# Two-layer conditioned encoder: mLSTM block, forgetting-attention block, squared-ReLU MLPs

A Trainium2 kernel in Tile, and a series of changes to it. Each change is traced through the code, then its result is given.

The residual stream is eight SBUF tiles `xt[j]` of 128 features by 512 tokens, and most weight matmuls split each operand into a high and a low F32R part and add three products in PSUM. Layer 0 runs an mLSTM with four heads, layer 1 a forgetting attention with sixteen heads in eight pairs, and each layer ends in an MLP worked through in four chunks. PSUM is shared out by tag, with four banks for `"A"`, three for `"B"` and one for `"C"`; most activation tiles take one of 37 slots of tag `"g"`, and narrow temporaries take one of eight slots of tag `"t"`. Modulation work after layer 0's first shift and scale waits in `fill` and is let in by `tick` and `need`. The scheduler derives the waits from tile accesses, and `pin` keeps chosen TensorE instructions at their place in the program.

## The inputs

The reference program's inputs, by name, type and shape:

~~~text
x: float32 [1, 512, 1024]
c: float32 [1, 1024]
ada_w: float32 [2, 1024, 6144]
ada_b: float32 [2, 6144]
a_w_in: float32 [1, 1024, 3080]
a_b_i: float32 [1, 4]
a_b_f: float32 [1, 4]
a_head_gain: float32 [1, 4, 256]
a_w_out: float32 [1, 1024, 1024]
kv_gain: float32 [1024]
b_w_kv: float32 [1024, 2064]
b_fg_bias: float32 [16]
b_w_q: float32 [1, 1024, 1024]
b_w_out: float32 [1, 1024, 1024]
mlp_w1: float32 [2, 1024, 4096]
mlp_w2: float32 [2, 4096, 1024]
final_gain: float32 [1024]
~~~

## The kernel

This version passes the check below.

~~~python
from contextlib import ExitStack
import concourse.bass as bass
import concourse.tile as tile
from concourse import mybir
from concourse._compat import with_exitstack
from concourse.masks import make_identity
F32 = mybir.dt.float32
F32R = mybir.dt.float32r
AF = mybir.ActivationFunctionType
ALU = mybir.AluOpType
AX = mybir.AxisListType
P = 128
D = 1024
S = 512
NJ = D // P
NT = S // P
EPS = 1e-6
HA, DQK, DV = 4, 128, 256
HB, DH = 16, 64
QSCALE = DQK ** -0.5
KSCALE = DH ** -0.5
POS = 1.0e30
VW = 2 * (DV + 2)
FILL = [(2, 2, 2, 2)] * 6 + [(0, 1, 1, 1), (1, 1, 1, 0)]
MID = 5
RATES = (1.0, 1.0, 1.0, 2.8, 1.05)
C_ADAB, C_HG, C_KV, C_FG, C_C, C_GA, C_GB = 0, 96, 104, 112, 120, 128, 129
N_COLS = 130
SH1, SC1, G1, SH2, SC2, G2 = range(6)
FULL = slice(0, S)
HALF = [slice(0, 256), slice(256, 512)]
@with_exitstack
def tile_encoder(ctx: ExitStack, tc, x, cols, sel, adaw0, adaw, win, wga, woa, wkv, wgb, wq, wob, w1, w2, out):
    nc = tc.nc
    outs = (out[0].rearrange("(p j n) -> p j n", p=P, j=NJ), out[1].rearrange("(t p c) -> t p c", t=2, p=P))
    mm = nc.tensor.matmul
    pin = tc.keep_in_program_order
    act = nc.scalar.activation
    dve = nc.vector
    stt = nc.vector.scalar_tensor_tensor
    const = ctx.enter_context(tc.tile_pool(name="const", bufs=1))
    xp = ctx.enter_context(tc.tile_pool(name="xp", bufs=NJ))
    wrp = ctx.enter_context(tc.tile_pool(name="wrp", bufs=3))
    wlp = ctx.enter_context(tc.tile_pool(name="wlp", bufs=5))
    whp = ctx.enter_context(tc.tile_pool(name="whp", bufs=5))
    vp = ctx.enter_context(tc.tile_pool(name="vp", bufs=NT))
    gw = ctx.enter_context(tc.tile_pool(name="gw", bufs=2))
    pad = ctx.enter_context(tc.tile_pool(name="pad", bufs=1))
    gp = ctx.enter_context(tc.tile_pool(name="gp", bufs=37))
    sm = ctx.enter_context(tc.tile_pool(name="sm", bufs=12))
    pp = ctx.enter_context(tc.tile_pool(name="pp", bufs=1, space=bass.MemoryType.PSUM))
    pad.tile([P, 32], F32, name="pad")
    cnt = [0]
    def nm(s):
        cnt[0] += 1
        return f"{s}_{cnt[0]}"
    def slot(dt=F32, n=S, name="g", tag="g"):
        if tag == "g":
            return gp.tile([P, S], dt, name=nm(name), tag="g")[:, :n]
        return gp.tile([P, S], dt, name=nm(name), tag=tag, bufs=8)[:, :n]
    def temp(name="t"):
        return gp.tile([P, 256], F32, name=nm(name), tag="t", bufs=8)
    def small(n, name="s"):
        return sm.tile([P, 16], F32, name=nm(name), tag="s")[:, :n]
    turn = [0]
    def bank(name, tag):
        return pp.tile([P, S], F32, name=nm(name), tag=tag, bufs={"A": 4, "B": 3, "C": 1}[tag])
    def flip():
        turn[0] ^= 1
        return ("AAAA", "BBBC")[turn[0]]
    nc.scalar.preload_act_table_set("natural_log_exp_and_others")
    col = const.tile([P, N_COLS], F32, name="col")
    nc.sync.dma_start(col, cols)
    xt = [xp.tile([P, S], F32, name=f"x{j}", tag="x") for j in range(NJ)]
    def colv(i, n=1, p0=0, p1=P):
        return col[p0:p1, i:i + n]
    cond = const.tile([P, NJ], F32, name="cond")
    act(cond, colv(C_C, NJ), AF.Exp, scale=-1.0)
    dve.tensor_scalar(cond, cond, 1.0, None, ALU.add)
    dve.reciprocal(cond, cond)
    dve.tensor_tensor(cond, cond, colv(C_C, NJ), op=ALU.mult)
    condb = slot(n=32 * NJ, name="condb").rearrange("p (j o) -> p j o", o=32)
    dve.tensor_copy(condb, cond.rearrange("p (j o) -> p j o", o=1).broadcast_to([P, NJ, 32]))
    ident = const.tile([P, P], F32, name="ident")
    make_identity(nc, ident)
    ones_d = const.tile([P, P], F32, name="ones_d")
    nc.gpsimd.memset(ones_d, 1.0 / D)
    ones32 = const.tile([P, 32], F32, name="ones32")
    nc.gpsimd.memset(ones32, 1.0)
    eps = const.tile([P, 1], F32, name="eps")
    nc.gpsimd.memset(eps, EPS)
    one = const.tile([P, 1], F32, name="one")
    nc.gpsimd.memset(one, 1.0)
    mod = [const.tile([P, 48], F32, name=f"mod{l}") for l in range(2)]
    omsc = [const.tile([P, 16], F32, name=f"omsc{l}") for l in range(2)]
    def modc(l, v, j):
        return mod[l][:, 8 * v + j:8 * v + j + 1]
    def raw_unit(ap):
        r = wrp.tile([P, 2, S], F32, name=nm("raw"), tag="raw")
        nc.sync.dma_start(r.rearrange("p a b -> p (a b)"), ap)
        return r
    def split(dst_hi, dst_lo, src):
        nc.scalar.copy(dst_hi, src)
        dve.tensor_tensor(dst_lo, src, dst_hi.bitcast(F32), op=ALU.subtract)
    def unit(ap, quiet=False):
        r = raw_unit(ap)
        lo = wlp.tile([P, 2, S], F32R, name=nm("wlo"), tag="wlo")
        hi = whp.tile([P, 2, S], F32R, name=nm("whi"), tag="whi")
        split(hi, lo, r)
        if not quiet:
            tick()
        return hi, lo
    def ada_rows(ps, n=P):
        rows = slot(name="adarow")[0:n]
        nc.scalar.copy(rows, ps[0:n])
        return rows
    def ada_cols(rows, n=P):
        tp = bank("adaT", "C")
        for b in range(4):
            nc.tensor.transpose(tp[:, b * n:(b + 1) * n], rows[:, b * P:(b + 1) * P], ident[0:n, 0:n])
        return tp
    def ada_load(q):
        u = [slot(name="u", tag=("kt", "qt")[q % 2]) for _ in range(NJ)]
        for k in range(NJ):
            nc.sync.dma_start(u[k], adaw0[q, k // 2, :, k % 2 * S:k % 2 * S + S])
        if q:
            return u
        return [[u[4 * e + k // 2][:, HALF[k % 2]] for k in range(NJ)] for e in range(2)]
    def ada_rows_first(u):
        n = u[0].shape[1]
        ps = bank("ada", "C")
        for k in (3, 0, 1, 2, 7, 4, 5, 6):
            c = 32 * (k % 4)
            pin(mm(ps[c:c + 32, :n], condb[:, k, :], u[k], start=k < 4, stop=k >= 4))
        rows = slot(name="adarow", n=n)
        nc.scalar.copy(rows, ps[:, :n])
        return rows
    def ada_first(j, rows):
        nj = rows.shape[1] // 256
        tp = bank("adaT", "C")
        for b in range(2 * nj):
            pin(nc.tensor.transpose(tp[:, b * P:(b + 1) * P], rows[:, b * P:(b + 1) * P], ident))
        t = small(2 * nj, "adat")
        dve.tensor_reduce(t, tp[:, :2 * nj * P].rearrange("p (b c) -> p b c", c=P)[:, :, 0:P:32], axis=AX.X, op=ALU.add)
        dve.tensor_tensor(mod[0][:, j:j + nj], t[:, 0::2], colv(C_ADAB + j, nj), op=ALU.add)
        stt(omsc[0][:, j:j + nj], t[:, 1::2], 1.0, colv(C_ADAB + 8 + j, nj), op0=ALU.add, op1=ALU.add)
    fill = []
    def ada_dve(l, vs):
        acc, st = {}, {}
        ng = 2 * len(vs)
        n = 32 * ng
        def step(g, kp):
            if kp == 0:
                acc[g] = gp.tile([P, S], F32, name=nm("adaacc"), tag="acc", bufs=4)
            q = 2 * (6 * l + vs[0] - 2) + g
            for kk in range(2):
                k = 2 * kp + kk
                u = wrp.tile([P, S], F32, name=nm("araw"), tag="araw", bufs=2)
                nc.sync.dma_start(u, adaw[q // 4, q % 4, kp, :, kk * S:kk * S + S])
                if k == 0:
                    dve.tensor_scalar(acc[g], u, cond[:, k:k + 1], None, ALU.mult)
                else:
                    stt(acc[g], u, cond[:, k:k + 1], acc[g], op0=ALU.mult, op1=ALU.add)
        def rows():
            ps = bank("ada", "C")
            last = mm(ps[n - 32:n, :], ones32, acc[ng - 1], start=True, stop=True)
            with tc.issue_after(last.ins):
                for g in range(ng - 1):
                    mm(ps[32 * g:32 * g + 32, :], ones32, acc[g], start=True, stop=True)
            st["rows"] = ada_rows(ps, n)
        def finish():
            tp = ada_cols(st["rows"], n)
            o = 8 * vs[0]
            dve.tensor_tensor(
                mod[l][:, o:o + 4 * ng].rearrange("p (c b) -> p c b", b=4),
                tp[:, 0:4 * n].rearrange("p (b q) -> p q b", q=n)[:, 0:n:32, :],
                colv(C_ADAB + 48 * l + o, 4 * ng).rearrange("p (c b) -> p c b", b=4), op=ALU.add)
            for v in vs:
                if v in (SC1, SC2):
                    o = 8 * (v // 3)
                    dve.tensor_scalar(omsc[l][:, o:o + 8], mod[l][:, 8 * v:8 * v + 8], 1.0, None, ALU.add)
        for g in range(ng):
            for kp in range(4):
                fill.append((l, vs[0], lambda g=g, kp=kp: step(g, kp), False))
        fill.append((l, vs[0], rows, True))
        fill.append((l, vs[0], finish, True))
    rate = [0.0, 0.0]
    held = [""]
    def tick():
        rate[1] += rate[0]
        while rate[1] >= 1.0 and fill and not (fill[0][3] and "C" in held[0]):
            rate[1] -= 1.0
            fill.pop(0)[2]()
    def need(l, v):
        while fill and fill[0][:2] <= (l, v):
            fill.pop(0)[2]()
    def squares(js, sl, acc=None, add=None):
        new = temp if sl.stop - sl.start <= 256 else slot
        for j in js:
            sq = new(name="sq")
            act(sq, xt[j][:, sl], AF.Square)
            if acc is None:
                acc = sq
            else:
                (add or dve).tensor_tensor(acc, acc, sq, op=ALU.add)
        return acc
    def rstd(sl, accs, r=None, put=lambda i: i):
        n = sl.stop - sl.start
        ps = bank("ms", "C")
        for i, acc in enumerate(accs):
            put(mm(ps[:, :n], ones_d, acc, start=i == 0, stop=i == len(accs) - 1))
        r = r if r is not None else (temp if n <= 256 else slot)(name="rstd")
        act(r, ps[:, :n], AF.Ln, bias=eps)
        act(r, r, AF.Exp, scale=-0.5)
        return r
    low = {}
    def squares_low():
        low["acc"] = squares(range(4), FULL, add=nc.gpsimd)
    def rstd_half(i, r=None, last=8):
        accs = [squares(range(4, last), HALF[i], low["acc"][:, HALF[i]])]
        if last < 8:
            accs.append(squares(range(last, 8), HALF[i]))
        return rstd(HALF[i], accs, r)
    def modulated(l, vsh, osc, r, sl, hi, lo, js=range(NJ)):
        n = sl.stop - sl.start
        new = temp if n <= 256 else slot
        for j in js:
            w = new(name="w")
            stt(w, xt[j][:, sl], omsc[l][:, osc + j:osc + j + 1], r, op0=ALU.mult, op1=ALU.mult)
            sh = modc(l, vsh, j)
            act(hi[j][:, sl], w, AF.Identity, bias=sh)
            stt(lo[j][:, sl], w, sh, hi[j][:, sl].bitcast(F32), op0=ALU.add, op1=ALU.subtract)
    def prod3(us, ps, k, m, sl, rhi, rlo, put=lambda i: i):
        wh, wl = us[k // 2]
        kk = k % 2
        c = slice(m * P, (m + 1) * P)
        put(mm(ps[:, sl], wh[:, kk, c], rlo[k][:, sl], start=k == 0, stop=False))
        put(mm(ps[:, sl], wl[:, kk, c], rhi[k][:, sl], start=False, stop=False))
        put(mm(ps[:, sl], wh[:, kk, c], rhi[k][:, sl], start=False, stop=k == NJ - 1))
    def gemm_a(aps, rhi, rlo, evac, halves=False, tag=None, between=None, us=None, mid=None, pre=None):
        us = us or (pre["us"] if pre else [])
        def step(ps, k, m, sl):
            prod3(us, ps, k, m, sl, rhi, rlo)
        sl = HALF[0] if halves else FULL
        tg = tag or flip()
        if mid:
            tg = tg.replace("C", "A")
        held[0] = tg
        ps = [pre["ps"][m] if pre and m in pre["ps"] else bank("ga", tg[m]) for m in range(4)]
        for k in range(NJ):
            if mid and k == MID:
                mid()
            if len(us) <= k // 2:
                us.append(unit(aps[k // 2], mid is not None))
            for m in range(4):
                if not (pre and m in pre["ps"] and k < pre["k"]):
                    step(ps[m], k, m, sl)
        for m in range(4):
            evac(m, ps[m], sl)
        if between:
            between()
        if halves:
            sl = HALF[1]
            tg = tag or flip()
            if mid:
                tg = {"BBBC": "BBBA", "AAAA": "AAAB"}[tg]
            if between:
                for m in range(4):
                    p = bank("ga", tg[m])
                    for k in range(NJ):
                        step(p, k, m, sl)
                    evac(m, p, sl)
            else:
                ps = [bank("ga", tg[m]) for m in range(4)]
                for k in range(NJ):
                    for m in range(4):
                        step(ps[m], k, m, sl)
                for m in range(4):
                    evac(m, ps[m], sl)
    def gemm_b(aps, lhi, llo, evac, halves=False, tag=None, mid=None):
        tg = tag or flip()
        if mid:
            tg = tg.replace("C", "A")
        held[0] = tg
        us = []
        for ts in ((0, 1), (2, 3)) if halves else (range(NT),):
            ps = {t: bank("gb", tg[t]) for t in ts}
            for k in range(NJ):
                if mid and k == MID and ts[0] == 0:
                    mid()
                if len(us) <= k // 2:
                    us.append(unit(aps[k // 2]))
                wh, wl = us[k // 2]
                kk = k % 2
                for t in ts:
                    c = slice(t * P, (t + 1) * P)
                    mm(ps[t], lhi[k][:, c], wl[:, kk], start=k == 0, stop=False)
                    mm(ps[t], llo[k][:, c], wh[:, kk], start=False, stop=False)
                    mm(ps[t], lhi[k][:, c], wh[:, kk], start=False, stop=k == NJ - 1)
            for t in ts:
                evac(t, ps[t])
    def gate_weights(wg, groups):
        G = whp.tile([P, NJ, P], F32R, name=nm("G"), tag="whi")
        nc.gpsimd.memset(G.bitcast(F32), 0.0)
        n = wg.shape[2]
        gr = gw.tile([P, NJ, 16], F32, name=nm("gr"), tag="gr")[:, :, :n]
        nc.sync.dma_start(gr, wg)
        for (c0, c1, o) in groups:
            nc.scalar.copy(G[:, :, o:o + c1 - c0], gr[:, :, c0:c1])
            dve.tensor_tensor(G[:, :, 64 + o:64 + o + c1 - c0], gr[:, :, c0:c1],
                              G[:, :, o:o + c1 - c0].bitcast(F32), op=ALU.subtract)
        return G
    def gates(G, rhi, rlo):
        ps = bank("gate", "B")
        for k in range(NJ):
            mm(ps, G[:, k], rlo[k], start=k == 0, stop=False)
            mm(ps, G[:, k], rhi[k], start=False, stop=k == NJ - 1)
        lo = slot(name="glo")
        nc.scalar.copy(lo[0:64], ps[64:128])
        return ps, lo
    def neg_logf_cumsum(z, n):
        a = slot(name="az")[0:n]
        act(a, z, AF.Abs)
        act(a, a, AF.Exp, scale=-1.0)
        act(a, a, AF.Ln, bias=one[0:n])
        b = slot(name="bz")[0:n]
        act(b, z, AF.Relu, scale=-1.0)
        dve.tensor_tensor(a, a, b, op=ALU.add)
        G = slot(name="G")[0:n]
        on = slot(name="on")[0:n]
        dve.memset(on, 1.0)
        dve.tensor_tensor_scan(G, on, a, 0.0, op0=ALU.mult, op1=ALU.add)
        return G, on
    def out_proj(l, w, yh, yl, between, pre=None):
        for gi in range(2):
            def ev(m, ps, sl, gi=gi):
                j = 4 * gi + m
                stt(xt[j][:, sl], ps[:, sl], modc(l, G1, j), xt[j][:, sl], op0=ALU.mult, op1=ALU.add)
            gemm_a([w[gi, i] for i in range(4)], yh, yl, ev, halves=gi == 1, between=between if gi == 1 else None,
                   pre=None if gi else pre)
            if gi == 0:
                squares_low()
    def mlstm(l, hhi, hlo, G0, qps, kpre, between):
        qh, ql, kh, kl = [], [], [], []
        def ev_q(m, ps, sl):
            qh.append(slot(F32R, name="qh", tag="qt"))
            ql.append(slot(F32R, name="ql", tag="qt"))
            act(qh[m], ps, AF.Copy, scale=QSCALE)
            stt(ql[m], ps, QSCALE, qh[m].bitcast(F32), op0=ALU.mult, op1=ALU.subtract)
        def ev_k(m, ps, sl):
            kh.append(slot(F32R, name="kh", tag="kt"))
            kl.append(slot(F32R, name="kl", tag="kt"))
            split(kh[m], kl[m], ps)
        for m in range(4):
            ev_q(m, qps[m], FULL)
        psg, glo = gates(G0, hhi, hlo)
        zz = slot(name="zz")
        stt(zz[0:64], psg[0:64], colv(C_GA, 1, 0, 64), glo[0:64], op0=ALU.add, op1=ALU.add)
        G, on = neg_logf_cumsum(zz[32:36], 4)
        pk = slot(name="pk")
        dve.memset(pk[0:64], 0.0)
        g = pk[0:4]
        dve.tensor_tensor(g, zz[0:4], G, op=ALU.add)
        M = slot(name="M")[0:4]
        dve.tensor_tensor_scan(M, on[0:4], g, 0.0, op0=ALU.mult, op1=ALU.max)
        e = slot(name="e")[0:4]
        dve.tensor_tensor(e, G, M, op=ALU.subtract)
        act(pk[32:36], e, AF.Exp)
        mr = slot(F32R, name="mr")
        dve.memset(mr[0:64].bitcast(F32), 0.0)
        nc.scalar.copy(mr[0:4], M)
        dve.tensor_tensor(mr[32:36], M, mr[0:4].bitcast(F32), op=ALU.subtract)
        tp = bank("gT", "C")
        for t in range(NT):
            nc.tensor.transpose(tp[:, t * 64:(t + 1) * 64], pk[0:64, t * P:(t + 1) * P], ident[0:64, 0:64])
        gc = const.tile([P, NT, 64], F32, name="gc")
        nc.scalar.copy(gc.rearrange("p t c -> p (t c)"), tp[:, :NT * 64])
        gemm_a([win[1, i] for i in range(4)], hhi, hlo, ev_k, tag="BBAA", pre=kpre)
        rate[0] = RATES[1]
        vh, vl, sig = {}, {}, {}
        def ev_v(c):
            def f(t, ps):
                a = vp.tile([P, VW], F32R, name=nm("vh"), tag="v").rearrange("p (h d) -> p h d", h=2)
                b = slot(F32R, name="vl").rearrange("p (h d) -> p h d", h=2)
                vh[t, c], vl[t, c] = a, b
                split(a[:, :, :DV], b, ps.rearrange("p (h d) -> p h d", h=2))
                nc.gpsimd.affine_select(a[:, :, DV:DV + 2], a[:, :, 0:2].bitcast(F32), pattern=[[0, 2], [0, 2]],
                                        compare_op=ALU.is_gt, fill=1.0, base=-1, channel_multiplier=0)
            return f
        def ev_o(c):
            def f(t, ps):
                a, s = slot(name="oa"), slot(name="os")
                act(a, ps, AF.Abs)
                dve.tensor_scalar(s, ps, 0.0, None, ALU.min)
                act(a, a, AF.Exp, scale=-1.0)
                act(a, a, AF.Ln, bias=one)
                dve.tensor_tensor(s, s, a, op=ALU.subtract)
                act(s, s, AF.Exp)
                sig[t, c] = s
            return f
        A = {}
        def scores(h):
            mb = bank("mb", "C")
            mm(mb, selr[:, h], mr[0:64], start=True, stop=True)
            for grp in ((0,), (1,), (2, 3)):
                ps = bank("sT", "B")
                W = slot(name="W")
                o = 0
                offs = []
                for j in grp:
                    n = S - j * P
                    ks = slice(j * P, (j + 1) * P)
                    q = slice(j * P, S)
                    mm(ps[:, o:o + n], kh[h][:, ks], ql[h][:, q], start=True, stop=False)
                    mm(ps[:, o:o + n], kl[h][:, ks], qh[h][:, q], start=False, stop=False)
                    mm(ps[:, o:o + n], kh[h][:, ks], qh[h][:, q], start=False, stop=True)
                    act(W[:, o:o + n], mb[:, q], AF.Exp, bias=gc[:, j, h:h + 1], scale=-1.0)
                    nc.gpsimd.affine_select(W[:, o:o + P], W[:, o:o + P], pattern=[[1, P]],
                                            compare_op=ALU.is_ge, fill=0.0, base=0, channel_multiplier=-1)
                    offs.append((j, o))
                    o += n
                dve.tensor_tensor(W[:, :o], ps[:, :o], W[:, :o], op=ALU.mult)
                ah, al = slot(F32R, name="ah"), slot(F32R, name="al")
                split(ah[:, :o], al[:, :o], W[:, :o])
                for j, oo in offs:
                    A[h, j] = (ah, al, oo)
        def mix(h):
            c, hh = h // 2, h % 2
            Dn = small(NT, "Dn")
            sq = small(NT, "ss")
            for i in range(NT):
                ps = bank("num", "B")
                n = DV + 2
                for j in range(i + 1):
                    ah, al, o = A[h, j]
                    b = slice(o + (i - j) * P, o + (i - j + 1) * P)
                    mm(ps[:, :n], al[:, b], vh[j, c][:, hh], start=j == 0, stop=False)
                    mm(ps[:, :DV], ah[:, b], vl[j, c][:, hh], start=False, stop=False)
                    mm(ps[:, :n], ah[:, b], vh[j, c][:, hh], start=False, stop=j == i)
                d = slice(hh * DV, (hh + 1) * DV)
                junk = temp(name="junk")
                act(junk, ps[:, :DV], AF.Square, accum_out=sq[:, i:i + 1])
                act(Dn[:, i:i + 1], ps[:, DV:DV + 1], AF.Abs)
                dve.tensor_tensor(sig[i, c][:, d], ps[:, :DV], sig[i, c][:, d], op=ALU.mult)
            dve.tensor_tensor(Dn, Dn, gc[:, :, 32 + h], op=ALU.max)
            dve.reciprocal(Dn, Dn)
            dve.tensor_tensor(sq, sq, Dn, op=ALU.mult)
            dve.tensor_tensor(sq, sq, Dn, op=ALU.mult)
            act(sq, sq, AF.Ln, scale=1.0 / DV, bias=eps)
            act(sq, sq, AF.Exp, scale=-0.5)
            dve.tensor_tensor(sq, sq, Dn, op=ALU.mult)
            for i in range(NT):
                d = slice(hh * DV, (hh + 1) * DV)
                dve.tensor_scalar(sig[i, c][:, d], sig[i, c][:, d], sq[:, i:i + 1], None, ALU.mult)
        yh, yl = [None] * NJ, [None] * NJ
        def ytrans(h):
            for f in range(2 * h, 2 * h + 2):
                ps = bank("yT", "C")
                b = slice((f % 4) * P, (f % 4 + 1) * P)
                for i in range(NT):
                    nc.tensor.transpose(ps[:, i * P:(i + 1) * P], sig[i, h // 2][:, b], ident)
                gn = colv(C_HG + f)
                yh[f], yl[f] = slot(F32R, name="yh", tag="kt"), slot(F32R, name="yl", tag="qt")
                act(yh[f], ps, AF.Copy, scale=gn)
                stt(yl[f], ps, gn, yh[f].bitcast(F32), op0=ALU.mult, op1=ALU.subtract)
        def vg(c):
            gemm_b([win[2 + c, i] for i in range(4)], hhi, hlo, ev_v(c), tag="AAAA", halves=c == 1)
        def og(c):
            gemm_b([win[4 + c, i] for i in range(4)], hhi, hlo, ev_o(c), tag="AAAA")
        vg(0)
        scores(0)
        scores(1)
        og(0)
        mix(0)
        scores(2)
        mix(1)
        scores(3)
        og(1)
        ytrans(0)
        ytrans(1)
        vg(1)
        mix(2)
        mix(3)
        ytrans(2)
        ytrans(3)
        need(l, G1)
        rate[0] = RATES[2]
        out_proj(l, woa, yh, yl, between)
    def fox(l, khi, klo, rs, mid, between):
        V = {}
        def ev_v(c):
            def f(t, ps):
                V[t, c] = slot(name="V")
                nc.scalar.copy(V[t, c], ps)
            return f
        gemm_b([wkv[2, i] for i in range(4)], khi, klo, ev_v(0), halves=True, mid=mid)
        gemm_b([wkv[3, i] for i in range(4)], khi, klo, ev_v(1))
        psg, glo = gates(gate_weights(wgb, [(0, 16, 0)]), khi, klo)
        zz = slot(name="zz")
        stt(zz[0:16], psg[0:16], colv(C_GB, 1, 0, 16), glo[0:16], op0=ALU.add, op1=ALU.add)
        G, _ = neg_logf_cumsum(zz[0:16], 16)
        Gh, Gl = slot(F32R, name="Gh"), slot(F32R, name="Gl")
        split(Gh[0:16], Gl[0:16], G)
        mask = slot(name="mask")
        nc.gpsimd.memset(mask, 0.0)
        nc.gpsimd.affine_select(mask[:, S - P:], mask[:, S - P:], pattern=[[-1, P]], compare_op=ALU.is_ge, fill=POS, base=0, channel_multiplier=1)
        oh, ol = [None] * NJ, [None] * NJ
        KF, K1, Q1 = {}, {}, {}
        def ev_k(c):
            def f(m, ps, sl):
                KF[4 * c + m] = slot(name="kf")
                nc.scalar.copy(KF[4 * c + m], ps)
            return f
        hhi, hlo = pairs("h")
        for sl, r in zip(HALF, rs):
            modulated(l, SH1, 0, r, sl, hhi, hlo)
        for c in range(2):
            gemm_a([wkv[c, i] for i in range(4)], khi, klo, ev_k(c))
        def halves(a):
            return slice(64 * a, 64 * a + 64), slice(64 - 64 * a, 128 - 64 * a)
        K2 = [[slot(F32R, name="k2", tag="kt") for _ in range(2)] for _ in range(2)]
        Q2 = [[slot(F32R, name="q2", tag="qt") for _ in range(2)] for _ in range(2)]
        for b in range(2):
            for a in range(2):
                oth = halves(a)[1]
                dve.memset(K2[b][a][oth].bitcast(F32), 0.0)
                dve.memset(Q2[b][a][oth].bitcast(F32), -1.0)
        def kprep(pr, a):
            own, oth = halves(a)
            h = 2 * pr + a
            k1, k2 = slot(F32R, name="k1", tag="kt"), K2[pr % 2][a]
            nc.scalar.copy(k1[own], KF[pr][own])
            nc.sync.dma_start(k1[oth].bitcast(F32), k1[own].bitcast(F32))
            nc.gpsimd.tensor_tensor(k2[own], KF[pr][own], k1[own].bitcast(F32), op=ALU.subtract)
            o = oth.start
            nc.sync.dma_start(k2[o:o + 1].bitcast(F32), Gh[h:h + 1].bitcast(F32))
            nc.sync.dma_start(k2[o + 1:o + 2].bitcast(F32), Gl[h:h + 1].bitcast(F32))
            K1[h] = k1
        def qproj(pr):
            st = {}
            def prod(k):
                if k == 0:
                    st["w"] = [w.rearrange("p a b -> p (a b)").rearrange("p (k m) -> p k m", m=P) for w in unit(wq[pr])]
                    st["ps"] = bank("q", "B" if pr == 1 else "C")
                wh, wl = st["w"]
                ps = st["ps"]
                mm(ps, wh[:, k], hlo[k], start=k == 0, stop=False)
                mm(ps, wl[:, k], hhi[k], start=False, stop=False)
                mm(ps, wh[:, k], hhi[k], start=False, stop=k == NJ - 1)
                if k == NJ - 1:
                    qh, ql = slot(F32R, name="qh"), slot(F32R, name="ql")
                    act(qh, ps, AF.Copy, scale=-KSCALE)
                    stt(ql, ps, -KSCALE, qh.bitcast(F32), op0=ALU.mult, op1=ALU.subtract)
                    for a in range(2):
                        own, oth = halves(a)
                        q1, q2 = slot(F32R, name="q1", tag="qt"), Q2[pr % 2][a]
                        for dst, src in ((q1[own], qh), (q1[oth], ql), (q2[own], qh)):
                            nc.sync.dma_start(dst.bitcast(F32), src[own].bitcast(F32))
                        Q1[2 * pr + a] = q1
            return [lambda k=k: prod(k) for k in range(NJ)]
        pre = {"us": []}
        def outp(k):
            if k == 0:
                pre["ps"] = {0: bank("ga", "C")}
            if k % 2 == 0:
                pre["us"].append(unit(wob[0, k // 2]))
            prod3(pre["us"], pre["ps"][0], k, 0, FULL, oh, ol)
            pre["k"] = k + 1
        LG, PT, OT = {}, {}, {}
        def logits(pr, i):
            n = (i + 1) * P
            ts = slice(i * P, n)
            for a in range(2):
                h = 2 * pr + a
                ps = bank("lg", "A")
                mm(ps[:, :n], Q1[h][:, ts], K1[h][:, :n], start=True, stop=False)
                mm(ps[:, :n], Q2[pr % 2][a][:, ts], K2[pr % 2][a][:, :n], start=False, stop=True)
                LG[a, i] = ps
        def softmax(pr, i):
            n = (i + 1) * P
            out = []
            for a in range(2):
                mx, dn = small(1, "mx"), small(1, "dn")
                p = temp(name="p")[:, :n] if n <= 256 else slot(name="p", n=n)
                dve.tensor_tensor_reduce(p, LG[a, i][:, :n], mask[:, S - n:], 1.0, POS, ALU.add, ALU.min, mx)
                act(p, p, AF.Exp, bias=mx, scale=-1.0, accum_out=dn)
                dve.reciprocal(dn, dn)
                dve.tensor_scalar(p, p, dn, None, ALU.mult)
                out.append(p)
            return out
        def transposed(pr, i, p):
            e = slice(i % 2 * P, i % 2 * P + P)
            for a in range(2):
                tp = bank("pT", "B")
                for j in range(i + 1):
                    nc.tensor.transpose(tp[:, j * P:(j + 1) * P], p[a][:, j * P:(j + 1) * P], ident)
                if i % 2 == 0:
                    PT[pr, i // 2, a] = [(gp if i else wrp).tile([P, S], F32, name=nm("pt"), tag="acc" if i else "araw", bufs=4 if i else 2)
                                 .rearrange("p (j q) -> p j q", j=2) for _ in range(i // 2 + 1)]
                for jp, t in enumerate(PT[pr, i // 2, a]):
                    js = slice(2 * jp, min(2 * jp + 2, i + 1))
                    src = tp[:, js.start * P:js.stop * P].rearrange("p (j q) -> p j q", q=P)
                    if a:
                        nc.scalar.copy(t[:, 0:js.stop - js.start, e], src)
                    else:
                        dve.tensor_copy(t[:, 0:js.stop - js.start, e], src)
        def weighted(pr, i):
            if i == 1:
                OT[pr] = bank("oT", "B")
            oT = OT[pr]
            for j in range(i + 1):
                q0 = P * max(j - i + 1, 0)
                for a in range(2):
                    h = 2 * pr + a
                    c = (h % 8) * DH
                    mm(oT[64 * a:64 * a + 64, (i - 1) * P + q0:(i + 1) * P], V[j, h // 8][:, c:c + DH], PT[pr, i // 2, a][j // 2][:, j % 2, q0:],
                       start=j == 0, stop=j == i)
            if i == NT - 1:
                oh[pr], ol[pr] = slot(F32R, name="oh"), slot(F32R, name="ol")
                split(oh[pr], ol[pr], oT)
        for pr in range(2):
            for a in range(2):
                kprep(pr, a)
        queue = [f for pr in range(NJ) for f in qproj(pr)]
        for _ in range(NJ):
            queue.pop(0)()
        steps = [(pr, i) for pr in range(NJ) for i in range(NT)]
        logits(*steps[0])
        logits(*steps[1])
        for _ in range(NJ):
            queue.pop(0)()
        queue += [lambda k=k: outp(k) for k in range(6)]
        ready = [softmax(*steps[0])]
        logits(*steps[2])
        ready.append(softmax(*steps[1]))
        for n, (pr, i) in enumerate(steps):
            if n + 3 < len(steps):
                logits(*steps[n + 3])
            if n + 2 < len(steps):
                ready.append(softmax(*steps[n + 2]))
            transposed(pr, i, ready.pop(0))
            if n and not i % 2:
                weighted(*steps[n - 1])
            for _ in range(FILL[pr][i]):
                queue.pop(0)()
            if i >= 2 and pr + 2 < NJ:
                kprep(pr + 2, i - 2)
        weighted(*steps[-1])
        out_proj(l, wob, oh, ol, between, pre)
    def mlp(l, hhi, hlo, mid, between):
        for c in range(4):
            uh, ul = [], []
            def ev1(m, ps, sl):
                r = temp(name="r") if sl.stop - sl.start <= 256 else slot(name="r")
                act(r, ps[:, sl], AF.Relu)
                dve.tensor_tensor(r, r, r, op=ALU.mult)
                split(cu[m][0][:, sl], cu[m][1][:, sl], r)
            for gi in range(2):
                tg = ("kt", "qt")[gi] if c % 2 == 0 else "g"
                cu = [(slot(F32R, name="uh", tag=tg), slot(F32R, name="ul", tag=tg)) for _ in range(4)]
                uh += [a for a, _ in cu]
                ul += [b for _, b in cu]
                gemm_a([w1[l, 2 * c + gi, i] for i in range(4)], hhi, hlo, ev1, halves=c == 0 and gi == 0, mid=mid if c == 0 and gi == 0 else None)
            need(l, G2)
            rate[0] = RATES[4]
            for gi in range(2):
                def ev2(m, ps, sl, gi=gi):
                    j = 4 * gi + m
                    stt(xt[j][:, sl], ps[:, sl], modc(l, G2, j), xt[j][:, sl], op0=ALU.mult, op1=ALU.add)
                gemm_a([w2[l, c, gi, i] for i in range(4)], uh, ul, ev2, halves=c == 3 and gi == 1, between=between if c == 3 and gi == 1 else None)
                if c == 3 and gi == 0:
                    squares_low()
    def pairs(name):
        return ([slot(F32R, name=name + "h") for _ in range(NJ)], [slot(F32R, name=name + "l") for _ in range(NJ)])
    hhi, hlo = pairs("h")
    for j in range(NJ):
        nc.sync.dma_start(xt[j], x[:, j])
    uq = [unit(win[0, 0])]
    u = ada_load(0)
    spare = bank("spare", "B")
    def idle(n, src):
        for _ in range(n):
            pin(mm(spare[:, :P], ones_d, src[:, :P], start=True, stop=True))
    for j in range(2, 5):
        idle(3, xt[j])
    r0 = rstd(FULL, [squares(range(6), FULL), squares((6, 7), FULL)], put=pin)
    idle(2, ident)
    qps = [bank("ga", "A") for _ in range(4)]
    def qproj0(k):
        for m in range(4):
            prod3(uq, qps[m], k, m, FULL, hhi, hlo, pin)
    rows = ada_rows_first(u[0])
    idle(2, ident)
    ada_first(0, rows)
    modulated(0, SH1, 0, r0, FULL, hhi, hlo, js=(0,))
    rows = ada_rows_first(u[1])
    idle(2, ident)
    ada_first(1, rows)
    modulated(0, SH1, 0, r0, FULL, hhi, hlo, js=(1,))
    u = ada_load(1)
    qproj0(0)
    rows = ada_rows_first(u)
    qproj0(1)
    ada_first(2, rows)
    kpre = {"us": [unit(win[1, 0])], "ps": {m: bank("ga", "B") for m in range(2)}, "k": 2}
    for q in range(1, 4):
        if q == 1:
            for k in range(2):
                for m in kpre["ps"]:
                    prod3(kpre["us"], kpre["ps"][m], k, m, FULL, hhi, hlo, pin)
        else:
            rows = ada_rows_first(u)
        uq.append(unit(win[0, q]))
        if q < 3:
            u = ada_load(q + 1)
        if q > 1:
            qproj0(2 * q - 2)
            ada_first(2 * q, rows)
            qproj0(2 * q - 1)
        modulated(0, SH1, 0, r0, FULL, hhi, hlo, js=(2 * q, 2 * q + 1))
        if q == 2:
            G0 = gate_weights(wga, [(0, 4, 0), (4, 8, 32)])
    qproj0(6)
    qproj0(7)
    selr = slot(F32R, name="selr")[0:64].rearrange("p (h m) -> p h m", h=HA)
    seld = slot(name="seld")[0:64]
    nc.sync.dma_start(seld, sel)
    nc.scalar.copy(selr.rearrange("p h m -> p (h m)"), seld)
    for l, vs in ((0, (G1, SH2)), (0, (SC2,)), (0, (G2,)), (1, (SH1, SC1)), (1, (G1, SH2)), (1, (SC2, G2))):
        ada_dve(l, vs)
    rate[0] = RATES[0]
    def norm2(l):
        t = {}
        def half(i):
            if i == 0:
                need(l, SC2)
                t["h"] = pairs("h")
            modulated(l, SH2, 8, rstd_half(i), HALF[i], *t["h"])
        return t, half
    t, half = norm2(0)
    mlstm(0, hhi, hlo, G0, qps, kpre, lambda: half(0))
    rate[0] = RATES[3]
    rs = []
    kv = []
    def kvnorm(i):
        if i == 0:
            kv.append([slot(F32R, name="kvh", tag="kt") for _ in range(NJ)])
            kv.append([slot(F32R, name="kvl", tag="qt") for _ in range(NJ)])
        sl = HALF[i]
        r = slot(name="rs", n=256)
        rs.append(rstd_half(i, r))
        for j in range(NJ):
            w = temp(name="w")
            stt(w, xt[j][:, sl], colv(C_KV + j), r, op0=ALU.mult, op1=ALU.mult)
            split(kv[0][j][:, sl], kv[1][j][:, sl], w)
    mlp(0, *t["h"], lambda: half(1), lambda: kvnorm(0))
    need(1, G2)
    t, half2 = norm2(1)
    fox(1, *kv, rs, lambda: kvnorm(1), lambda: half2(0))
    def final():
        i, sl = 0, HALF[0]
        ws = [slot(name="o") for _ in range(4)]
        def gain(js):
            for j in js:
                act(ws[j // 2][:, 256 * (j % 2):256 * (j % 2) + 256], xt[j][:, sl], AF.Copy, scale=colv(C_FG + j))
        gain(range(7))
        rf = rstd_half(i)
        gain((7,))
        for jp in range(4):
            for e in range(2):
                o = ws[jp][:, 256 * e:256 * e + 256]
                (nc.gpsimd if jp == 3 else dve).tensor_tensor(o, o, rf, op=ALU.mult)
            (nc.sync, nc.scalar)[jp % 2].dma_start(outs[0][:, 2 * jp:2 * jp + 2], ws[jp].rearrange("p (e n) -> p e n", e=2))
    def final_turned():
        sl = HALF[1]
        ws = [slot(name="o") for _ in range(4)]
        g = [ws[j // 2][:, j % 2 * 256:j % 2 * 256 + 256] for j in range(NJ)]
        def gain(js):
            for j in js:
                act(g[j], xt[j][:, sl], AF.Copy, scale=colv(C_FG + j))
        gain(range(7))
        accs = [squares(range(4, 7), sl, low["acc"][:, sl]), squares((7,), sl)]
        gain((7,))
        tp = {(t, f): bank("oT", "AB"[f]) for f in range(2) for t in range(2)}
        def turn(js):
            for j in js:
                for t in range(2):
                    pin(nc.tensor.transpose(tp[t, j // 4][:, j % 4 * P:(j % 4 + 1) * P], g[j][:, t * P:(t + 1) * P], ident))
        turn(range(7))
        ms = bank("ms", "C")
        for t in range(2):
            for i, acc in enumerate(accs):
                pin(mm(ms[:, t:t + 1], acc[:, t * P:(t + 1) * P], ones_d[:, 0:1], start=i == 0, stop=i == 1))
        turn((7,))
        rf = small(2, "rf")
        act(rf, ms[:, :2], AF.Ln, bias=eps)
        act(rf, rf, AF.Exp, scale=-0.5)
        for f in range(2):
            for t in range(2):
                o = slot(name="o")
                if t:
                    act(o, tp[t, f], AF.Copy, scale=rf[:, t:t + 1])
                else:
                    dve.tensor_scalar(o, tp[t, f], rf[:, t:t + 1], None, ALU.mult)
                (nc.sync, nc.scalar)[t].dma_start(outs[1][t, :, f * S:(f + 1) * S], o)
    mlp(1, *t["h"], lambda: half2(1), lambda: final())
    final_turned()
def _units(w):
    import numpy as np
    k, n = w.shape
    a = w.reshape(k // 256, 2, P, n // S, S).transpose(3, 0, 2, 1, 4)
    return np.ascontiguousarray(a).reshape(n // S, k // 256, P, 2 * S)
def _cols(v):
    import numpy as np
    return np.ascontiguousarray(np.asarray(v).reshape(-1, P).T)
def kernel(x, c, ada_w, ada_b, a_w_in, a_b_i, a_b_f, a_head_gain, a_w_out,
           kv_gain, b_w_kv, b_fg_bias, b_w_q, b_w_out, mlp_w1, mlp_w2, final_gain):
    import numpy as np
    import concourse.bacc as _bacc
    import concourse.tile as _tile
    from concourse import mybir as _mybir
    from concourse.bass_utils import run_bass_kernel_spmd as _run
    n = np.asarray
    x, ada_w, ada_b, a_w_in, a_w_out = n(x), n(ada_w), n(ada_b), n(a_w_in), n(a_w_out)
    b_w_kv, b_w_q, b_w_out, mlp_w1, mlp_w2 = n(b_w_kv), n(b_w_q), n(b_w_out), n(mlp_w1), n(mlp_w2)
    f32 = np.float32
    gcols = np.zeros((P, 2), f32)
    gcols[0:4, 0] = n(a_b_i)[0]
    gcols[32:36, 0] = n(a_b_f)[0]
    gcols[0:16, 1] = n(b_fg_bias)
    cols = np.concatenate([_cols(ada_b[0]), _cols(ada_b[1]), _cols(n(a_head_gain)[0].reshape(-1)), _cols(kv_gain),
                           _cols(final_gain), _cols(n(c)[0]), gcols], axis=1)
    sel = np.zeros((64, HA, P), f32)
    for h in range(HA):
        sel[h, h] = 1.0
        sel[32 + h, h] = 1.0
    def gate_w(w):
        return np.ascontiguousarray(w.reshape(NJ, P, -1).transpose(1, 0, 2))
    ada0 = _units(ada_w[0][:, :2048].reshape(D, 2, 8, P).transpose(0, 2, 1, 3).reshape(D, 2048))
    first = ada0[0].reshape(4, P, 2, 2, 256).transpose(3, 0, 1, 2, 4)
    ada0 = np.concatenate([first.reshape(4, 2, P, 512).transpose(0, 2, 1, 3).reshape(1, 4, P, 2 * S), ada0[1:]])
    arrays = {
        "x": np.ascontiguousarray(x[0].T.reshape(NJ, P, S).transpose(1, 0, 2)),
        "cols": np.ascontiguousarray(cols),
        "sel": sel.reshape(64, HA * P),
        "adaw0": np.ascontiguousarray(ada0),
        "adaw": np.concatenate([_units(ada_w[0][:, 2048:]), _units(ada_w[1])]).reshape(5, 4, 4, P, 2 * S),
        "win": _units(a_w_in[0][:, :3072]),
        "wga": gate_w(a_w_in[0][:, 3072:]),
        "woa": _units(a_w_out[0]),
        "wkv": _units(b_w_kv[:, :2048]),
        "wgb": gate_w(b_w_kv[:, 2048:]),
        "wq": np.ascontiguousarray(b_w_q[0].reshape(NJ, P, NJ, P).transpose(2, 1, 0, 3)).reshape(NJ, P, NJ * P),
        "wob": _units(b_w_out[0]),
        "w1": np.stack([_units(mlp_w1[l]) for l in range(2)]),
        "w2": np.stack([np.stack([_units(mlp_w2[l][1024 * i:1024 * (i + 1)]) for i in range(4)]) for l in range(2)]),
    }
    nc = _bacc.Bacc("TRN2", target_bir_lowering=False, num_devices=1)
    args, feed = [], {}
    for name, a in arrays.items():
        feed[f"in_{name}_dram"] = a
        args.append(nc.dram_tensor(f"in_{name}_dram", a.shape, _mybir.dt.from_np(a.dtype), kind="ExternalInput").ap())
    args.append(nc.dram_tensor("out_0_dram", (2, D * S // 2), _mybir.dt.float32, kind="ExternalOutput").ap())
    with _tile.TileContext(nc) as tc:
        tile_encoder(tc, *args)
    r = _run(nc, [feed], core_ids=[0])
    got = np.asarray(r.results[0]["out_0_dram"])
    first = got[0].reshape(P, NJ, S // 2).transpose(2, 1, 0).reshape(S // 2, D)
    return np.concatenate([first, got[1].reshape(S // 2, D)]).reshape(1, S, D)
~~~

## The check

Each version is built for the chip and then run in the instruction-level simulator with its race detector on. The run must end, and the outputs must be finite and agree with the reference within bounds. A version can fail by a data race (a PSUM bank conflict among them), a semaphore race, a deadlock, NaN or inf, wrong values, a read of memory that it has not written, or a refusal by the build. The simulator fills memory that was never written with NaN and refuses most reads of bytes that still belong to an earlier tile. Tile gives a tile its slot at its first write; tiles of one tag take their slots in the order in which the code first writes them, while other ready work may be reordered; a deadlock over slots is found when the kernel is built.

## Change 1, to the kernel above

~~~diff
--- before.py
+++ after.py
@@ -119,13 +119,13 @@
         for b in range(4):
             nc.tensor.transpose(tp[:, b * n:(b + 1) * n], rows[:, b * P:(b + 1) * P], ident[0:n, 0:n])
         return tp
-    def ada_load(q):
+    def ada_load(q, parts=(FULL,)):
         u = [slot(name="u", tag=("kt", "qt")[q % 2]) for _ in range(NJ)]
-        for k in range(NJ):
-            nc.sync.dma_start(u[k], adaw0[q, k // 2, :, k % 2 * S:k % 2 * S + S])
-        if q:
-            return u
-        return [[u[4 * e + k // 2][:, HALF[k % 2]] for k in range(NJ)] for e in range(2)]
+        for c in parts:
+            for k in range(NJ):
+                o = k % 2 * S
+                nc.sync.dma_start(u[k][:, c], adaw0[q, k // 2, :, o + c.start:o + c.stop])
+        return [[u[k][:, c] for k in range(NJ)] for c in parts]
     def ada_rows_first(u):
         n = u[0].shape[1]
         ps = bank("ada", "C")
@@ -676,43 +676,33 @@
     for j in range(NJ):
         nc.sync.dma_start(xt[j], x[:, j])
     uq = [unit(win[0, 0])]
-    u = ada_load(0)
-    spare = bank("spare", "B")
-    def idle(n, src):
-        for _ in range(n):
-            pin(mm(spare[:, :P], ones_d, src[:, :P], start=True, stop=True))
-    for j in range(2, 5):
-        idle(3, xt[j])
+    u = ada_load(0, HALF)
     r0 = rstd(FULL, [squares(range(6), FULL), squares((6, 7), FULL)], put=pin)
-    idle(2, ident)
     qps = [bank("ga", "A") for _ in range(4)]
     def qproj0(k):
         for m in range(4):
             prod3(uq, qps[m], k, m, FULL, hhi, hlo, pin)
-    rows = ada_rows_first(u[0])
-    idle(2, ident)
-    ada_first(0, rows)
+    rows = [ada_rows_first(u[0])]
+    ada_first(0, rows[0])
     modulated(0, SH1, 0, r0, FULL, hhi, hlo, js=(0,))
     rows = ada_rows_first(u[1])
-    idle(2, ident)
     ada_first(1, rows)
     modulated(0, SH1, 0, r0, FULL, hhi, hlo, js=(1,))
-    u = ada_load(1)
+    u, = ada_load(1)
     qproj0(0)
-    rows = ada_rows_first(u)
     qproj0(1)
-    ada_first(2, rows)
     kpre = {"us": [unit(win[1, 0])], "ps": {m: bank("ga", "B") for m in range(2)}, "k": 2}
     for q in range(1, 4):
+        rows = ada_rows_first(u)
         if q == 1:
             for k in range(2):
                 for m in kpre["ps"]:
                     prod3(kpre["us"], kpre["ps"][m], k, m, FULL, hhi, hlo, pin)
-        else:
-            rows = ada_rows_first(u)
+                if k == 0:
+                    ada_first(2, rows)
         uq.append(unit(win[0, q]))
         if q < 3:
-            u = ada_load(q + 1)
+            u, = ada_load(q + 1)
         if q > 1:
             qproj0(2 * q - 2)
             ada_first(2 * q, rows)
@@ -836,14 +826,11 @@
         sel[32 + h, h] = 1.0
     def gate_w(w):
         return np.ascontiguousarray(w.reshape(NJ, P, -1).transpose(1, 0, 2))
-    ada0 = _units(ada_w[0][:, :2048].reshape(D, 2, 8, P).transpose(0, 2, 1, 3).reshape(D, 2048))
-    first = ada0[0].reshape(4, P, 2, 2, 256).transpose(3, 0, 1, 2, 4)
-    ada0 = np.concatenate([first.reshape(4, 2, P, 512).transpose(0, 2, 1, 3).reshape(1, 4, P, 2 * S), ada0[1:]])
     arrays = {
         "x": np.ascontiguousarray(x[0].T.reshape(NJ, P, S).transpose(1, 0, 2)),
         "cols": np.ascontiguousarray(cols),
         "sel": sel.reshape(64, HA * P),
-        "adaw0": np.ascontiguousarray(ada0),
+        "adaw0": _units(ada_w[0][:, :2048].reshape(D, 2, 8, P).transpose(0, 2, 1, 3).reshape(D, 2048)),
         "adaw": np.concatenate([_units(ada_w[0][:, 2048:]), _units(ada_w[1])]).reshape(5, 4, 4, P, 2 * S),
         "win": _units(a_w_in[0][:, :3072]),
         "wga": gate_w(a_w_in[0][:, 3072:]),
~~~

The change drops the `idle` matmuls and their `spare` bank, gives `ada_load` column parts so the host can pass `adaw0` as plain `_units`, and moves `ada_rows_first` to just before the `kpre` products and `ada_first(2, rows)` in among them. Two things are to be checked: whether each `HALF` slice of `adaw0[0]` holds the columns `ada_first` assigns, and whether the pinned order lets tag `"C"`'s single bank pass between its tiles.

The `transpose(0, 2, 1, 3)` orders the 2048 columns as 128 shift columns, then 128 scale columns, for each `j`, and `_units` puts row block `k` of chunk `q` at `adaw0[q, k // 2]`, offset `k % 2 * S`. Chunk 0 therefore holds `j` = 0 in columns 0–255 and `j` = 1 in 256–511. `ada_load(0, HALF)` copies `o + c.start:o + c.stop` into `u[k][:, c]`, so `u[0]` carries `j` = 0 and `u[1]` carries `j` = 1. With 256 columns `nj` is 1, and `t[:, 0::2]` and `t[:, 1::2]` are that `j`'s shift and scale.

Tag `"C"` has one bank. `ms` is freed by the `Ln`, each `ada` bank by `nc.scalar.copy(rows, ps[:, :n])`, each `adaT` bank by `dve.tensor_reduce`; none of these needs a later matmul. At `q == 1` the pinned order is eight `ada` matmuls, six `kpre` matmuls, four transposes, six more. The `kpre` matmuls use two `"B"` banks and `hhi`, `hlo` tiles written earlier. `ada_first(2, rows)` precedes the `modulated` that needs it.

Verdict: it passes the check.

Result: the version passed the check.

## Change 2, on top of change 1

~~~diff
--- before.py
+++ after.py
@@ -333,6 +333,9 @@
         return G, on
     def out_proj(l, w, yh, yl, between, pre=None):
         for gi in range(2):
+            if gi and l == 0:
+                need(l, SC2)
+                rate[0] = 0.0
             def ev(m, ps, sl, gi=gi):
                 j = 4 * gi + m
                 stt(xt[j][:, sl], ps[:, sl], modc(l, G1, j), xt[j][:, sl], op0=ALU.mult, op1=ALU.add)
@@ -677,29 +680,39 @@
         nc.sync.dma_start(xt[j], x[:, j])
     uq = [unit(win[0, 0])]
     u = ada_load(0, HALF)
+    spare = bank("spare", "B")
+    def idle(n, src):
+        for _ in range(n):
+            pin(mm(spare[:, :P], ones_d, src[:, :P], start=True, stop=True))
+    for j in range(2, 5):
+        idle(3, xt[j])
     r0 = rstd(FULL, [squares(range(6), FULL), squares((6, 7), FULL)], put=pin)
+    idle(2, ident)
     qps = [bank("ga", "A") for _ in range(4)]
     def qproj0(k):
         for m in range(4):
             prod3(uq, qps[m], k, m, FULL, hhi, hlo, pin)
-    rows = [ada_rows_first(u[0])]
-    ada_first(0, rows[0])
+    rows = ada_rows_first(u[0])
+    idle(2, ident)
+    ada_first(0, rows)
     modulated(0, SH1, 0, r0, FULL, hhi, hlo, js=(0,))
     rows = ada_rows_first(u[1])
+    idle(2, ident)
     ada_first(1, rows)
     modulated(0, SH1, 0, r0, FULL, hhi, hlo, js=(1,))
     u, = ada_load(1)
     qproj0(0)
+    rows = ada_rows_first(u)
     qproj0(1)
+    ada_first(2, rows)
     kpre = {"us": [unit(win[1, 0])], "ps": {m: bank("ga", "B") for m in range(2)}, "k": 2}
     for q in range(1, 4):
-        rows = ada_rows_first(u)
         if q == 1:
             for k in range(2):
                 for m in kpre["ps"]:
                     prod3(kpre["us"], kpre["ps"][m], k, m, FULL, hhi, hlo, pin)
-                if k == 0:
-                    ada_first(2, rows)
+        else:
+            rows = ada_rows_first(u)
         uq.append(unit(win[0, q]))
         if q < 3:
             u, = ada_load(q + 1)
@@ -763,28 +776,23 @@
             (nc.sync, nc.scalar)[jp % 2].dma_start(outs[0][:, 2 * jp:2 * jp + 2], ws[jp].rearrange("p (e n) -> p e n", e=2))
     def final_turned():
         sl = HALF[1]
-        ws = [slot(name="o") for _ in range(4)]
-        g = [ws[j // 2][:, j % 2 * 256:j % 2 * 256 + 256] for j in range(NJ)]
-        def gain(js):
-            for j in js:
-                act(g[j], xt[j][:, sl], AF.Copy, scale=colv(C_FG + j))
-        gain(range(7))
+        g = [temp(name="o") for _ in range(NJ)]
+        tp = {}
+        for j in range(NJ):
+            act(g[j], xt[j][:, sl], AF.Copy, scale=colv(C_FG + j))
         accs = [squares(range(4, 7), sl, low["acc"][:, sl]), squares((7,), sl)]
-        gain((7,))
-        tp = {(t, f): bank("oT", "AB"[f]) for f in range(2) for t in range(2)}
-        def turn(js):
-            for j in js:
-                for t in range(2):
-                    pin(nc.tensor.transpose(tp[t, j // 4][:, j % 4 * P:(j % 4 + 1) * P], g[j][:, t * P:(t + 1) * P], ident))
-        turn(range(7))
         ms = bank("ms", "C")
         for t in range(2):
             for i, acc in enumerate(accs):
-                pin(mm(ms[:, t:t + 1], acc[:, t * P:(t + 1) * P], ones_d[:, 0:1], start=i == 0, stop=i == 1))
-        turn((7,))
+                mm(ms[:, t:t + 1], acc[:, t * P:(t + 1) * P], ones_d[:, 0:1], start=i == 0, stop=i == 1)
         rf = small(2, "rf")
         act(rf, ms[:, :2], AF.Ln, bias=eps)
         act(rf, rf, AF.Exp, scale=-0.5)
+        for f in range(2):
+            for t in range(2):
+                tp[t, f] = bank("oT", "AB"[f])
+                for j in range(4):
+                    pin(nc.tensor.transpose(tp[t, f][:, j * P:(j + 1) * P], g[4 * f + j][:, t * P:(t + 1) * P], ident))
         for f in range(2):
             for t in range(2):
                 o = slot(name="o")
~~~

The change restores `idle` and the earlier startup order, drains `fill` through `SC2` before layer 0's second `out_proj` group, and rebuilds `final_turned` with eight `temp` tiles transposed after the `ms` matmuls. Two things are to be checked: whether the `squares` temps can get tag `"t"` slots while `g` awaits its transposes, and whether `need(l, SC2)` runs where its tag `"C"` banks can be had.

`g = [temp(name="o") for _ in range(NJ)]` makes eight tiles of tag `"t"`, which has `bufs=8`, and the eight `act(g[j], ...)` calls write them before any square. Each `g[j]` lives until its two transposes have read it. On 256 columns `squares` also picks `temp`, so its first `sq`, for `xt[4]`, needs a ninth slot.

The transposes stand in the code after the four `mm(ms[:, t:t + 1], ...)`, and `pin` keeps them behind those matmuls on TensorE. The `ms` matmuls read `accs`, which needs that `sq`. So `sq` waits for a slot held by `g`, `g` waits for its transposes, the transposes wait for `ms`, and `ms` waits for `sq`. All eight slots have a holder inside the circle.

`need(l, SC2)` runs after group 0's four `evac` calls, and `squares_low` takes no bank. `rows` and `finish` each take the one `"C"` bank and return it through `nc.scalar.copy` and `dve.tensor_tensor`, so that place holds. The circle in `final_turned` stops the build.

Verdict: it deadlocks.

Result: the version deadlocked.

~~~text
DeadlockException: Deadlock detected!
Tile sq_2133_10770 (needed by I-10771, InstActivation from kernel.py::201) is waiting for a slot of tag 't' of pool 'gp' (bufs=8); all of that tag's slots are held by o_2125_10754, o_2126_10755, o_2127_10756, o_2128_10757, o_2129_10758, o_2130_10759, o_2131_10760, o_2132_10761.
If the tiles on a line above must be live at the same time, raise bufs= for their tag or give some of them another tag.
  line 859, in kernel: with _tile.TileContext(nc) as tc:
~~~

## Change 3, to the kernel above

~~~diff
--- before.py
+++ after.py
@@ -538,16 +538,15 @@
             K1[h] = k1
         def qproj(pr):
             st = {}
-            def prod(k):
-                if k == 0:
+            def prod(k, part):
+                if k == 0 and part == 0:
                     st["w"] = [w.rearrange("p a b -> p (a b)").rearrange("p (k m) -> p k m", m=P) for w in unit(wq[pr])]
                     st["ps"] = bank("q", "B" if pr == 1 else "C")
                 wh, wl = st["w"]
                 ps = st["ps"]
-                mm(ps, wh[:, k], hlo[k], start=k == 0, stop=False)
-                mm(ps, wl[:, k], hhi[k], start=False, stop=False)
-                mm(ps, wh[:, k], hhi[k], start=False, stop=k == NJ - 1)
-                if k == NJ - 1:
+                lhs, rhs = ((wh, hlo), (wl, hhi), (wh, hhi))[part]
+                pin(mm(ps, lhs[:, k], rhs[k], start=k == 0 and part == 0, stop=k == NJ - 1 and part == 2))
+                if k == NJ - 1 and part == 2:
                     qh, ql = slot(F32R, name="qh"), slot(F32R, name="ql")
                     act(qh, ps, AF.Copy, scale=-KSCALE)
                     stt(ql, ps, -KSCALE, qh.bitcast(F32), op0=ALU.mult, op1=ALU.subtract)
@@ -557,14 +556,16 @@
                         for dst, src in ((q1[own], qh), (q1[oth], ql), (q2[own], qh)):
                             nc.sync.dma_start(dst.bitcast(F32), src[own].bitcast(F32))
                         Q1[2 * pr + a] = q1
-            return [lambda k=k: prod(k) for k in range(NJ)]
+            return [lambda k=k, part=part: prod(k, part) for k in range(NJ) for part in range(3)]
         pre = {"us": []}
-        def outp(k):
-            if k == 0:
+        def outp(k, part):
+            if k == 0 and part == 0:
                 pre["ps"] = {0: bank("ga", "C")}
-            if k % 2 == 0:
+            if k % 2 == 0 and part == 0:
                 pre["us"].append(unit(wob[0, k // 2]))
-            prod3(pre["us"], pre["ps"][0], k, 0, FULL, oh, ol)
+            wh, wl = pre["us"][k // 2]
+            lhs, rhs = ((wh, ol), (wl, oh), (wh, oh))[part]
+            pin(mm(pre["ps"][0], lhs[:, k % 2, 0:P], rhs[k], start=k == 0 and part == 0, stop=False))
             pre["k"] = k + 1
         LG, PT, OT = {}, {}, {}
         def logits(pr, i):
@@ -588,12 +589,14 @@
                 dve.tensor_scalar(p, p, dn, None, ALU.mult)
                 out.append(p)
             return out
-        def transposed(pr, i, p):
+        def transposed(pr, i, p, others):
             e = slice(i % 2 * P, i % 2 * P + P)
             for a in range(2):
                 tp = bank("pT", "B")
                 for j in range(i + 1):
-                    nc.tensor.transpose(tp[:, j * P:(j + 1) * P], p[a][:, j * P:(j + 1) * P], ident)
+                    pin(nc.tensor.transpose(tp[:, j * P:(j + 1) * P], p[a][:, j * P:(j + 1) * P], ident))
+                    if others:
+                        others.pop(0)()
                 if i % 2 == 0:
                     PT[pr, i // 2, a] = [(gp if i else wrp).tile([P, S], F32, name=nm("pt"), tag="acc" if i else "araw", bufs=4 if i else 2)
                                  .rearrange("p (j q) -> p j q", j=2) for _ in range(i // 2 + 1)]
@@ -622,14 +625,14 @@
             for a in range(2):
                 kprep(pr, a)
         queue = [f for pr in range(NJ) for f in qproj(pr)]
-        for _ in range(NJ):
+        for _ in range(3 * NJ):
             queue.pop(0)()
         steps = [(pr, i) for pr in range(NJ) for i in range(NT)]
         logits(*steps[0])
         logits(*steps[1])
-        for _ in range(NJ):
+        for _ in range(3 * NJ):
             queue.pop(0)()
-        queue += [lambda k=k: outp(k) for k in range(6)]
+        queue += [lambda k=k, part=part: outp(k, part) for k in range(6) for part in range(3)]
         ready = [softmax(*steps[0])]
         logits(*steps[2])
         ready.append(softmax(*steps[1]))
@@ -638,11 +641,12 @@
                 logits(*steps[n + 3])
             if n + 2 < len(steps):
                 ready.append(softmax(*steps[n + 2]))
-            transposed(pr, i, ready.pop(0))
+            others = [queue.pop(0) for _ in range(3 * FILL[pr][i])]
+            transposed(pr, i, ready.pop(0), others)
             if n and not i % 2:
                 weighted(*steps[n - 1])
-            for _ in range(FILL[pr][i]):
-                queue.pop(0)()
+            for f in others:
+                f()
             if i >= 2 and pr + 2 < NJ:
                 kprep(pr + 2, i - 2)
         weighted(*steps[-1])
~~~

The change splits `qproj` and `outp` into single matmuls, pins them and the transposes in program order, and issues them between the transposes of `transposed`. Two things are to be checked: whether each pinned instruction can get its operands, banks and tag `"g"` slots without waiting on a later pinned one, and whether `outp` reads `oh[k]` and `ol[k]` only after `weighted` has set them.

Step `(2, 2)` issues `logits(*steps[n + 3])`, which is `(3, 1)`, and then its transposes, which `pin` holds behind those matmuls. Only these transposes free the two 384-column `p` tiles of `(2, 2)`. The softmax of `(2, 3)` was issued one step before. When its `a` = 1 tile asks for tag `"g"`, all 37 slots are held: `Gh`, `Gl` 2, `V` 8, `hhi`, `hlo` 16, `mask` 1, `KF[5]` to `KF[7]` 3, `oh`, `ol` of pairs 0 and 1 4, and `p` 3.

Tag `"A"` has four banks, held by `(2, 3)` `a` = 1, both of `(3, 0)`, and `(3, 1)` `a` = 0. The first waits for the stuck softmax; the other three wait behind it, since their `mx` tiles come later in tag `"s"`. So `(3, 1)` `a` = 1 gets no bank, the transposes stay behind it, and no `p` is released: a closed circle.

`outp` runs from `(6, 1)` to `(7, 2)` for `k` 0 to 5, and `weighted` sets `oh[5]` at `(6, 0)`, so that place holds.

Verdict: it deadlocks.

Result: the version deadlocked.

~~~text
DeadlockException: Deadlock detected!
Tile k1_1447_7033 (needed by I-7034, InstTensorCopy from kernel.py::532) is waiting for a slot of tag 'kt' of pool 'gp' (bufs=8); all of that tag's slots are held by k1_1329_6637, k1_1344_6695, k1_1388_6835, k1_1403_6893, k2_1183_6145, k2_1184_6146, k2_1185_6147, k2_1186_6148.
Tile whi_1635_7640 (needed by I-7641, InstTensorCopy from kernel.py::103) is waiting for a slot of tag 'whi' of pool 'whp' (bufs=5); all of that tag's slots are held by whi_1356_6726, whi_1415_6924, whi_1474_7122, whi_1533_7320, whi_1607_7559.
[cut]
~~~
